# A change to a kernel

A Trainium2 kernel in Tile. Each change is traced through the code before it is run; then its result is given, and at the end why.

## The inputs

From the reference program:

~~~python
D_MODEL = 1024
BATCH = 1
SEQ = 512
DEPTH = 1
SB_HEADS = 8
SB_HEAD_DIM = 64
SB_WIDTH = SB_HEADS * SB_HEAD_DIM
Q_BLOCK = 128
RW_HEADS = 8
RW_HEAD_DIM = 64
RW_WIDTH = RW_HEADS * RW_HEAD_DIM
DECAY_LORA = 64
ICLR_LORA = 64
GATE_LORA = 128
GN_EPS = 64e-5
D_FF = 4 * D_MODEL
PLE_DIM = 256
NORM_EPS = 1e-6
SB_COLS = 3 * SB_WIDTH
RW_COLS = 3 * RW_WIDTH + DECAY_LORA + ICLR_LORA + GATE_LORA
GATE_COLS = 2 * D_MODEL
IN_COLS = SB_COLS + RW_COLS + GATE_COLS
kernel_name = "hybrid_stickbreak_rwkv7_gated_block"
_drawn_inputs = setup_inputs
def setup_inputs(seed: int = 0) -> dict:
    key = jax.random.key(seed)
    ks = jax.random.split(key, 26)
    nrm = lambda k, shape, fan_in: jax.random.normal(k, shape, jnp.float32) * (fan_in ** -0.5)
    gain = lambda k, shape: 1.0 + 0.02 * jax.random.normal(k, shape, jnp.float32)
    L = DEPTH
    return {
        "x": jax.random.normal(ks[0], (BATCH, SEQ, D_MODEL), jnp.float32),
        "p": jax.random.normal(ks[1], (DEPTH, BATCH, SEQ, PLE_DIM), jnp.float32),
        "attn_norm_g": gain(ks[2], (L, D_MODEL)),
        "w_in": nrm(ks[3], (L, D_MODEL, IN_COLS), D_MODEL),
        "shift_mu": jax.random.uniform(ks[4], (L, RW_COLS), jnp.float32, 0.0, 1.0),
        "decay_w0": jax.random.uniform(ks[5], (L, RW_WIDTH), jnp.float32, -3.0, 1.0),
        "decay_w2": 0.5 * nrm(ks[6], (L, DECAY_LORA, RW_WIDTH), DECAY_LORA),
        "iclr_a0": 0.1 * jax.random.normal(ks[7], (L, RW_WIDTH), jnp.float32),
        "iclr_a2": 0.5 * nrm(ks[8], (L, ICLR_LORA, RW_WIDTH), ICLR_LORA),
        "gate_g2": nrm(ks[9], (L, GATE_LORA, RW_WIDTH), GATE_LORA),
        "k_k": 0.85 + 0.02 * jax.random.normal(ks[10], (L, RW_WIDTH), jnp.float32),
        "k_a": gain(ks[11], (L, RW_WIDTH)),
        "r_k": 0.1 * jax.random.normal(ks[12], (L, RW_HEADS, RW_HEAD_DIM), jnp.float32),
        "ln_x_w": gain(ks[13], (L, RW_WIDTH)),
        "ln_x_b": 0.01 * jax.random.normal(ks[14], (L, RW_WIDTH), jnp.float32),
        "w_up_sb": nrm(ks[15], (L, SB_WIDTH, D_MODEL), SB_WIDTH),
        "w_up_rw": nrm(ks[16], (L, RW_WIDTH, D_MODEL), RW_WIDTH),
        "w_out": nrm(ks[17], (L, D_MODEL, D_MODEL), D_MODEL),
        "mlp_norm_g": gain(ks[18], (L, D_MODEL)),
        "w_ff1": nrm(ks[19], (L, D_MODEL, D_FF), D_MODEL),
        "w_ff2": nrm(ks[20], (L, D_FF, D_MODEL), D_FF),
        "ple_norm_g": gain(ks[21], (L, D_MODEL)),
        "w_ple_gate": nrm(ks[22], (L, D_MODEL, D_MODEL), D_MODEL),
        "w_ple_proj": nrm(ks[23], (L, PLE_DIM, D_MODEL), PLE_DIM),
        "final_norm_g": gain(ks[24], (D_MODEL,)),
    }
def setup_inputs(seed=0):
    import zlib
    import numpy as np
    out = dict(_drawn_inputs(seed))
    spreads = {}
    factors = {'attn_norm_g': 4.111,
     'decay_w2': 4.08,
     'iclr_a0': 4.384,
     'k_k': 200.0,
     'k_a': 8.0,
     'ln_x_w': 200.0,
     'ln_x_b': 200.0,
     'mlp_norm_g': 23.814,
     'ple_norm_g': 200.0,
     'final_norm_g': 23.02,
     'p': 16.207,
     'w_ple_gate': 34.358,
     'w_ple_proj': 16.116}
    for name, (base, spread) in spreads.items():
        noise = np.random.default_rng([zlib.crc32(name.encode()), seed]).standard_normal(out[name].shape)
        drawn = base * np.exp(spread * noise) if base else spread * noise
        out[name] = __import__('jax').numpy.asarray(drawn.astype(out[name].dtype))
    for name, factor in factors.items():
        out[name] = (out[name] * factor).astype(out[name].dtype)
    return out
~~~

## The kernel

This version passes the check below. Parts that the changes do not touch are left out, as marked.

~~~python
from contextlib import ExitStack, nullcontext
from itertools import cycle, islice
import numpy as np
import concourse.bass as bass
import concourse.tile as tile
from concourse import mybir
from concourse._compat import with_exitstack
F32 = mybir.dt.float32
F32R = mybir.dt.float32r
BF16 = mybir.dt.bfloat16
AF = mybir.ActivationFunctionType
ALU = mybir.AluOpType
PSUM = bass.MemoryType.PSUM
DRAM = bass.MemoryType.DRAM
P = 128
T = 512
D = 1024
KT = D // P
HP = 4
C = 64
NC = T // C
CP = NC // 2
DECAY = float(np.exp(-0.5))
NORM_EPS = 1e-6
GN_EPS = 64e-5
COLS = {}
# ... lines 27 to 31 left out
NCOLS = _n
U_PLE, U_QKV, U_RW, U_GSB, U_GRW, U_UPSB, U_UPRW, U_OUT, U_FF1, U_FF2, U_GATE = range(11)
UNITS = {U_PLE: 2, U_QKV: 12, U_RW: 14, U_GSB: 8, U_GRW: 8, U_UPSB: 4, U_UPRW: 4, U_OUT: 8, U_FF1: 32, U_FF2: 32, U_GATE: 8}
U_S12, U_S3, U_S4 = range(11, 14)
UBASE = {}
# ... lines 37 to 40 left out
NUNITS = _n
SEVEN = {(1, 2), (2, 0), (2, 2), (3, 0), (3, 2)}
EARLY = (1, 3)
# ... lines 44 to 68 left out
CONSTS, COFF = make_consts()
NCONST = COFF[K_BO]
PADX = 504
PAD = 156
@with_exitstack
def tile_block(ctx: ExitStack, tc: tile.TileContext, xT, xt, pT, wts, lora, cols_d, gfin_d, consts_d, out, dbg=None):
    nc = tc.nc
    act, dve, pool, pe, sync = nc.scalar, nc.vector, nc.gpsimd, nc.tensor, nc.sync
    HALVES = (slice(0, 64), slice(64, 128))
    def r32(ap):
        return ap.bitcast(F32)
    const = ctx.enter_context(tc.tile_pool(name="const", bufs=1))
    wpool = ctx.enter_context(tc.tile_pool(name="wpool", bufs=3))
    dpool = ctx.enter_context(tc.tile_pool(name="dpool", bufs=1, space=DRAM))
    ple_d = dpool.tile([P, T // P, 512], F32, name="ple_d")
    o_sb = dpool.tile([P, HP, T], F32, name="o_sb")
    gates = dpool.tile([P, 2 * KT, T], F32, name="gates")
    upsb = dpool.tile([P, KT, T], F32, name="upsb")
    cst = const.tile([P, NCONST], F32, name="cst")
    cols = const.tile([P, NCOLS], F32, name="cols")
    bones = const.tile([P, P], F32R, name="bones")
    omm = const.tile([P, 14], F32, name="omm")
    const.tile([P, PAD], F32, name="pad")
    st2 = const.tile([P, 6, 4], F32, name="st2")
    lora_w = const.tile([P, 1024], F32, name="lora_w")
    w2a2, g2 = lora_w[:, 0:512], lora_w[:, 512:1024]
    def cc(k, w):
        return cst[:, COFF[k]:COFF[k] + w]
    ident, onesd = cc(K_ID, P), cc(K_ONE, P)
    def col(name, i):
        return cols[:, COLS[name] + i:COLS[name] + i + 1]
    LNEXP = "natural_log_exp_and_others"
# ... lines 101 to 105 left out
    def mixes(hp):
        return [(U_RW, 4 + hp), (U_RW, hp), (U_RW, 8 + hp)]
    FILL = [mixes(1) + [(U_GSB, 0), (U_GSB, 1)], mixes(2) + [(U_GSB, 2), (U_GSB, 3)], mixes(3) + [(U_GSB, 4), (U_GSB, 5)],
# ... lines 109 to 123 left out
    ready, loaded, sums12 = {}, [], {}
    state = {"i": 0, "used": 0, "due": 0}
    AHEAD = 3
    homes = {}
# ... lines 128 to 130 left out
    def unit(i):
        if seq[i][0] == U_FF2:
            return wts[UBASE[U_FF2] + seq[i][1] * 8 + FF2_FROM[seq[i][2]] + seq[i][3]]
        if seq[i][0] == U_S12:
            return wts[UBASE[U_FF1] + seq[i][1] * 8 + seq[i][2] + 4]
        return wts[UBASE[seq[i][0]] + seq[i][1]]
    def load_to(n):
        while len(loaded) < min(n, len(seq)):
            i = len(loaded)
            loaded.append(None)
            if seq[i] not in sources and seq[i][0] not in (U_S3, U_S4):
                loaded[i] = wpool.tile([P, 1024], F32, name="w_raw", bufs=4)
                sync.dma_start(out=loaded[i], in_=unit(i))
    def four_sums(i):
        load_to(i + 1)
        a, b = loaded[i - 1], loaded[i]
        x = sums12[seq[i][1:]] = sP4["pool"].tile([P, 3, 512], F32, name="s124")
        dve.tensor_tensor(out=x[:, 0], in0=b[:, 0:512], in1=b[:, 512:1024], op=ALU.add)
        dve.tensor_tensor(out=x[:, 1], in0=x[:, 0], in1=a[:, 0:512], op=ALU.subtract)
        dve.tensor_tensor(out=b[:, 0:512], in0=a[:, 0:512], in1=b[:, 0:512], op=ALU.subtract)
        dve.tensor_tensor(out=x[:, 2], in0=a[:, 512:1024], in1=x[:, 1], op=ALU.subtract)
    def made(i):
        kind = seq[i][0]
# ... lines 154 to 165 left out
    def fetch_to(n, ahead=0):
        while state["i"] < min(n, len(seq)):
            i = state["i"]
            state["i"] += 1
            load_to(i + 1 + ahead)
            raw = made(i)
            if seq[i] in homes:
                hi, lo = homes[seq[i]]()
            elif seq[i][0] == U_S4:
                hi = wpool.tile([P, 512], F32R, name="w_hi4", bufs=1)
                lo = wpool.tile([P, 512], F32R, name="w_lo4", bufs=1)
            else:
                hi = wpool.tile([P, 1024], F32R, name="w_hi")
                lo = wpool.tile([P, 1024], F32R, name="w_lo")
            with tc.issue_after(state["hx"]) if seq[i] == (U_FF1, 4) else nullcontext():
                state["cast"] = act.copy(out=hi, in_=raw).ins
            dve.tensor_tensor(out=lo, in0=raw, in1=r32(hi), op=ALU.subtract)
            ready.setdefault(seq[i], []).append((hi, lo))
    def weights(*u):
        assert seq[state["used"]] == u, (seq[state["used"]], u)
        state["used"] += 1
        fetch_to(state["used"])
        state["due"] = 3
        return ready[u].pop(0)
    def mm3(ps, w, base, rhs, k, first, last, t=slice(0, T), skip=False):
        hi, lo = w
        xh, xl = rhs
        wh, wl = hi[:, base + k * P:base + (k + 1) * P], lo[:, base + k * P:base + (k + 1) * P]
        pe.matmul(ps, wh, xh[:, k, t], start=first, stop=False, skip_group_check=skip)
        pe.matmul(ps, wh, xl[:, k, t], start=False, stop=False, skip_group_check=skip)
        pe.matmul(ps, wl, xh[:, k, t], start=False, stop=last, skip_group_check=skip)
        step()
    def step():
        state["due"] -= 1
        if state["due"] == 0:
            fetch_to(state["used"] + AHEAD - 1, 1)
    def rows3(ps, w, rhs, tt, k, first, last, cs=slice(0, 512)):
        xh, xl = (r[:, :, tt * P:(tt + 1) * P] for r in rhs)
        for j in range(2):
            wh, wl = (p_.rearrange("p (j f) -> p j f", j=2)[:, j, cs] for p_ in w)
            pe.matmul(ps, xh[:, k + j], wh, start=first and j == 0, stop=False, skip_group_check=True)
            pe.matmul(ps, xh[:, k + j], wl, start=False, stop=False, skip_group_check=True)
            pe.matmul(ps, xl[:, k + j], wh, start=False, stop=last and j == 1, skip_group_check=True)
            step()
    def product(ps, w, rhs, nk=KT, base=0, t=slice(0, T)):
        for k in range(nk):
            mm3(ps, w, base, rhs, k, k == 0, k == nk - 1, t)
    def product_steps(ps, w, rhs):
        for k in range(KT):
            mm3(ps, w, 0, rhs, k, k == 0, k == KT - 1)
            yield
    def split(hi, lo, src):
        act.copy(out=hi, in_=src)
        dve.tensor_tensor(out=lo, in0=src, in1=r32(hi), op=ALU.subtract)
    def sum_squares(pool_, src, k, ssum):
        if k == 0:
            act.activation(out=ssum, in_=src, func=AF.Square)
            return
        sq = pool_.tile([P, T], F32, name="sq", bufs=2)[:, 0:src.shape[-1]]
        act.activation(out=sq, in_=src, func=AF.Square)
        if k == 1:
            dve.scalar_tensor_tensor(out=ssum, in0=sq, scalar=NORM_EPS * D / P, in1=ssum, op0=ALU.add, op1=ALU.add)
        else:
            dve.tensor_tensor(out=ssum, in0=ssum, in1=sq, op=ALU.add)
    def root(r, n, v):
        vi, ri = v.bitcast(mybir.dt.int32), r.bitcast(mybir.dt.int32)
        dve.tensor_scalar(out=ri, in0=vi, scalar1=1, scalar2=None, op0=ALU.logical_shift_right)
        dve.tensor_scalar(out=ri, in0=ri, scalar1=-1.0, scalar2=float(0x5f3759df), op0=ALU.mult, op1=ALU.add)
        for _ in range(3):
            dve.tensor_tensor(out=n, in0=r, in1=r, op=ALU.mult)
            dve.scalar_tensor_tensor(out=n, in0=n, scalar=-0.5, in1=v, op0=ALU.mult, op1=ALU.mult)
            dve.scalar_tensor_tensor(out=r, in0=n, scalar=1.5, in1=r, op0=ALU.add, op1=ALU.mult)
    def newton(r, n, vh, eng):
        eng.tensor_scalar(out=n, in0=r, scalar1=r, scalar2=vh, op0=ALU.mult, op1=ALU.mult)
        return eng.tensor_scalar(out=r, in0=n, scalar1=1.5, scalar2=r, op0=ALU.add, op1=ALU.mult)
    def rsqrt(r, nt, src):
        act.activation(out=r, in_=src, func=AF.Ln)
        act.activation(out=r, in_=r, func=AF.Exp, scale=-0.5)
        square = act.activation(out=nt, in_=r, func=AF.Square)
        dve.scalar_tensor_tensor(out=nt, in0=nt, scalar=-0.5, in1=src, op0=ALU.mult, op1=ALU.mult)
        dve.scalar_tensor_tensor(out=r, in0=nt, scalar=1.5, in1=r, op0=ALU.add, op1=ALU.mult)
        return square
    def rstd_of(pool_, ps, ssum, r=None):
        n = ssum.shape[-1]
        pe.matmul(ps, onesd, ssum, start=True, stop=True)
        if r is None:
            r = pool_.tile([P, T], F32, name="rstd", bufs=2)[:, 0:n]
        nt = pool_.tile([P, T], F32, name="nt", bufs=1)[:, 0:n]
        state["square"] = rsqrt(r, nt, ps)
        return r
    pr = ctx.enter_context(tc.tile_pool(name="pr", bufs=1, side="right"))
    o_rw = pr.tile([P, HP, T], F32, name="o_rw")
    orw = []
    sP = ctx.enter_context(ExitStack())
    pa = sP.enter_context(tc.tile_pool(name="pa", bufs=1))
    psm = ctx.enter_context(tc.tile_pool(name="psm", bufs=2, space=PSUM))
    with ExitStack() as sA:
        h_hi = pa.tile([P, KT, T], F32R, name="h_hi")
        h_lo = pa.tile([P, KT, T], F32R, name="h_lo")
        h = (h_hi, h_lo)
        rs = pa.tile([P, T], F32, name="rs")
        def drive(*parts):
            parts = [list(p_) for p_ in parts]
            todo = [[n, g_, 0] for n, g_ in parts if n]
            while todo:
                t = min(todo, key=lambda x: (x[2] + 0.5) / x[0])
                t[2] += 1
                if next(t[1], "end") == "end":
                    todo.remove(t)
        t12 = pa.tile([P, T], F32, name="t12")
        t13 = pa.tile([P, T], F32, name="t13")
        def mixed(i, dst):
            w = weights(U_RW, i)
            ps = psm.tile([P, T], F32, name="ps_m")
            yield from product_steps(ps, w, h)
            u = pa.tile([P, T], F32, name="u", tag="gg", bufs=2)
            dve.tensor_tensor(out=u, in0=ps, in1=rs, op=ALU.mult)
            act.activation(out=dst, in_=u, func=AF.Copy, scale=omm[:, i:i + 1])
            dve.scalar_tensor_tensor(out=dst[:, 1:T], in0=u[:, 0:T - 1], scalar=col("mu", i),
                                     in1=dst[:, 1:T], op0=ALU.mult, op1=ALU.add)
        mix = {}
        def mixed_unit(i):
            mix[i] = pa.tile([P, T], F32, name="mix", bufs=4)
            yield from mixed(i, mix[i])
        def early_mixes():
            yield from mixed(12, t12)
            yield from mixed(13, t13)
            for u in mixes(0):
                yield from mixed_unit(u[1])
        with ExitStack() as s1:
            p1 = s1.enter_context(tc.tile_pool(name="p1", bufs=2))
            ps1 = s1.enter_context(tc.tile_pool(name="ps1", bufs=2, space=PSUM))
            def ps_z():
                return ps1.tile([P, T], F32, name="ps_z", bufs=5)
            ZB = [0, 512, 1024, 896]
            ZN = [512, 384, 256, 128]
            BANKS = [(0, 512), (512, 512), (1024, 256)]
            warm = p1.tile([P, T], BF16, name="warm", tag="sp")
# ... lines 304 to 308 left out
            ssum = p1.tile([P, T], F32, name="ssum", tag="wl")
            raws = [wpool.tile([P, 1024], F32, name="w_raw", bufs=4) for _ in range(2)]
            first_w = [[wpool.tile([P, 1024], F32R, name=n) for n in ("w_hi", "w_lo")] for _ in range(2)]
            xs_in = {}
            def first_weights(i, part):
                cs = slice(part * 512, part * 512 + 512)
                sync.dma_start(out=raws[i][:, cs], in_=unit(i)[:, cs])
                split(first_w[i][0][:, cs], first_w[i][1][:, cs], raws[i][:, cs])
            def first_x(k):
                x_in = p1.tile([P, 2, T], F32, name="x_in", tag=("sp", "sph", "spl", "wh")[k // 2]) if k % 2 == 0 else xs_in[k - 1][0]
                sync.dma_start(out=x_in[:, k % 2, :], in_=xT[:, k, :])
                xs_in[k] = x_in, x_in[:, k % 2, :]
                act.activation(out=h_hi[:, k, :], in_=xs_in[k][1], func=AF.Copy, scale=col("attn_g", k))
                dve.scalar_tensor_tensor(out=h_lo[:, k, :], in0=xs_in[k][1], scalar=col("attn_g", k), in1=r32(h_hi[:, k, :]),
                                         op0=ALU.mult, op1=ALU.subtract)
            first_weights(0, 0)
            first_x(0)
# ... lines 326 to 332 left out
            loaded.extend(raws)
            state["i"] = 2
            for i in range(2):
                ready[seq[i]] = [tuple(first_w[i])]
# ... lines 337 to 340 left out
            first = p1.tile([P, 4 * P], F32, name="first", tag="sums", bufs=1)
            sync.dma_start(out=first, in_=consts_d[:, NCONST:NCONST + 4 * P])
            tri, neg = (p1.tile([P, P], F32R, name=n, bufs=1) for n in ("tri", "neg"))
            ident_b, caus_b = (p1.tile([P, P], BF16, name=n, bufs=1) for n in ("ident_b", "caus_b"))
            def c1(k):
                return first[:, COFF[k] - NCONST:COFF[k] - NCONST + P]
            heads, late = {}, []
            qls = [[p1.tile([P, T], F32R, name=f"ql{n}{hh}", bufs=1) for hh in range(2)] for n in range(2)]
            for ql in qls:
                for hh in range(2):
                    pool.memset(r32(ql[hh][HALVES[1 - hh]]), 0.0)
            def projected(hp, i, ps):
                if i == 0:
                    t = p1.tile([P, T], F32, name="qT", tag="qkv", bufs=3)
                    dve.scalar_tensor_tensor(out=t, in0=ps, scalar=0.125, in1=rs, op0=ALU.mult, op1=ALU.mult)
                    qq = [p1.tile([P, T], F32R, name=f"qq{hh}") for hh in range(2)]
                    ql = qls[hp % 2]
                    for hh, (sl, ot) in enumerate((HALVES, HALVES[::-1])):
                        act.copy(out=qq[hh][sl], in_=t[sl])
                        pool.tensor_copy(out=qq[hh][ot], in_=t[sl])
                        dve.tensor_tensor(out=ql[hh][sl], in0=t[sl], in1=r32(qq[hh][sl]), op=ALU.subtract)
                    heads[hp] = [qq, ql]
                elif i == 1:
                    t = p1.tile([P, T], F32, name="kT", tag="qkv", bufs=3)
                    dve.tensor_tensor(out=t, in0=ps, in1=rs, op=ALU.mult)
                    kk = [p1.tile([P, T], F32R, name=f"kk{hh}") for hh in range(2)]
# ... lines 367 to 370 left out
                else:
                    t = p1.tile([P, T], F32, name="vT", tag="qkv", bufs=3)
                    dve.tensor_tensor(out=t, in0=ps, in1=rs, op=ALU.mult)
                    late.append([3, hp, t])
            def token_major(hp, t):
                ps = psm.tile([P, T], F32, name="ps_m")
                for j in range(4):
                    pe.transpose(out=ps[:, j * P:(j + 1) * P], in_=t[:, j * P:(j + 1) * P], identity=ident)
                vv = p1.tile([P, 4, 2, 2, 64], F32R, name="vv")
                ps4 = ps.rearrange("p (j h d) -> p j h d", j=4, h=2)
                act.copy(out=vv[:, :, :, 0, :], in_=ps4)
                dve.tensor_tensor(out=vv[:, :, :, 1, :], in0=ps4, in1=r32(vv[:, :, :, 0, :]), op=ALU.subtract)
                heads[hp] += [vv, p1.tile([P, T], F32, name="oo", bufs=1)]
            def projections(hp, which=range(3)):
                for i in which:
                    w = weights(U_QKV, i * 4 + hp)
                    ps = psm.tile([P, T], F32, name="ps_m") if (hp, i) > (1, 0) else ps_z()
                    yield from product_steps(ps, w, h)
                    projected(hp, i, ps)
            BLOCKS = ((2, (2,)), (1, (1, 3)), (0, (0,)))
            def z(zt, j, lo=0, n=None):
                b = 0 if j == 0 else (2 if j == 2 else 1)
                s = ZB[j] - BANKS[b][0] + lo
                n = ZN[j] - lo if n is None else n
                return zt[b][:, s:s + n]
            def scores(hp, hh, got):
                qq, ql, kk = heads[hp][:3]
                sp = p1.tile([P, 1280], F32, name="sp")
                sph = p1.tile([P, 1280], F32R, name="sph")
                spl = p1.tile([P, 1280], F32R, name="spl")
                zt = {}
                got.update(zt=zt, sp=sp, sph=sph, spl=spl)
                for b, js in BLOCKS:
# ... lines 404 to 416 left out
                    if b == 1:
                        sums = p1.tile([P, 512], F32, name="sums", bufs=1)
                        hi, lo = (p1.tile([P, 640], F32R, name=name) for name in ("sums_hi", "sums_lo"))
# ... lines 420 to 430 left out
            def attend(hp, hh, got):
# ... lines 432 to 434 left out
                wh = p1.tile([P, 1280], F32R, name="wh")
                wl = p1.tile([P, 1280], F32R, name="wl")
                ps_o = ps1.tile([P, T], F32, name="ps_o", bufs=1)
                def output(js):
                    for j in js:
                        for part in (wh, wl):
                            pe.matmul(ps_o[:, j * P:T], vv[:, j, hh, :, :].rearrange("p a d -> p (a d)"),
                                      part[:, ZB[j]:ZB[j] + ZN[j]], start=j == 2 and part is wh, stop=j == 0 and part is wl,
                                      skip_group_check=True)
# ... lines 444 to 467 left out
            pss = [psm.tile([P, T], F32, name="ps_m") for _ in range(2)]
# ... lines 469 to 487 left out
            def early():
                for hp in range(1, HP):
                    yield from projections(hp)
                yield from early_mixes()
            def with_late(steps):
                for _ in steps:
                    for l in late[:]:
                        l[0] -= 1
                        if l[0] < 0:
                            late.remove(l)
                            token_major(*l[1:])
                    yield
# ... lines 500 to 502 left out
            NSTEP = 11
# ... lines 504 to 511 left out
        with ExitStack() as s2:
            p2 = s2.enter_context(tc.tile_pool(name="p2", bufs=1))
            ps2 = s2.enter_context(tc.tile_pool(name="ps2", bufs=4, space=PSUM))
            keep = p2.tile([P, T], F32, name="keep", tag="tmp", bufs=5)
# ... lines 516 to 522 left out
            Sb = [p2.tile([P, P], F32, name=f"S{i}") for i in range(6)]
# ... lines 524 to 526 left out
            Z = p2.tile([P, 8, P], F32, name="Z")
            pool.memset(Z, 0.0)
            NBIG, NMID = 9, 3
            def ps_gen():
                return ps2.tile([P, T], F32, name="ps_g", bufs=3)
            lw, lx = (p2.tile([P, 2, T], F32R, name=n, tag="big", bufs=NBIG) for n in ("lw", "lx"))
            lxl = [p2.tile([P, T], F32R, name=f"lxl{i}", tag="tmp", bufs=5) for i in range(2)]
# ... lines 534 to 541 left out
            for hp in range(HP):
                csl = slice(hp * P, (hp + 1) * P)
                for i, (name, got) in enumerate((("w0", cum_), ("a0", a_all))):
# ... lines 545 to 547 left out
                    t = p2.tile([P, T], F32, name=name, bufs=HP)
# ... lines 549 to 553 left out
            def ps_chain():
                return ps2.tile([P, T], F32, name="ps_c", bufs=2)
            def tmp(dt=F32):
                return p2.tile([P, T], dt, name="tmp", bufs=5)
            def head_sums(src):
                sh, sl_ = tmp(F32R), tmp(F32R)
                act.copy(out=sh, in_=src)
                dve.tensor_tensor(out=sl_, in0=src, in1=r32(sh), op=ALU.subtract)
                yield
                ps = ps_gen()
                pe.matmul(ps, bones, sh, start=True, stop=False)
                pe.matmul(ps, bones, sl_, start=False, stop=True)
                return ps
            osb, done = [], []
            def fill(u, i):
# ... lines 569 to 572 left out
                if u == U_UPSB:
                    if not osb:
                        for j in range(2):
                            t = [p2.tile([P, 2, T], F32R, name="osb", tag="big", bufs=NBIG) for _ in range(2)]
# ... lines 577 to 593 left out
                ps = psm.tile([P, T], F32, name="ps_m")
                yield from product_steps(ps, w, h)
                gg = pa.tile([P, T], F32, name="gg", bufs=2)
                dve.tensor_tensor(out=gg, in0=ps, in1=rs, op=ALU.mult)
                sync.dma_start(out=gates[:, i + (KT if u == U_GRW else 0), :], in_=gg)
                if (u, i) == (U_GRW, 7):
                    both = pa.tile([P, 2, HP, T], F32R, name="orw", tag="h_hi")
# ... lines 601 to 603 left out
            def prepare(hp, got):
# ... lines 605 to 607 left out
                gx = p2.tile([P, NC, C + 1], F32, name="gx")
# ... lines 609 to 611 left out
                gc_ = p2.tile([P, NC], F32, name="gc_", bufs=2)
# ... lines 613 to 629 left out
                Q = p2.tile([P, CP, 6, C], F32, name="Q", bufs=2)
                BK = p2.tile([P, NC, 2, C], F32, name="BK", tag="big", bufs=NBIG)
                BK4 = BK.rearrange("p (cp q) s t -> p cp (q s) t", q=2)
                def ct(x):
                    return x.rearrange("p (cp q t) -> p cp q t", cp=CP, q=2)
# ... lines 635 to 652 left out
                bon = p2.tile([P, T], F32, name="bon", bufs=2)
                dve.tensor_tensor(out=bon, in0=ps, in1=v_, op=ALU.mult)
                BKt = p2.tile([P, NC, P], F32, name="BKt", tag="big", bufs=NBIG)
# ... lines 656 to 662 left out
                Vt = p2.tile([P, CP, P], F32, name="Vt", tag="mid", bufs=NMID)
# ... lines 664 to 667 left out
                UV = p2.tile([P, CP, 2, P], F32, name="UV", tag="big", bufs=NBIG)
# ... lines 669 to 671 left out
                MA = p2.tile([P, 8, P], F32, name="MA", tag="big", bufs=NBIG)
# ... lines 673 to 677 left out
                LM = p2.tile([P, 8, 2, C], F32, name="LM", tag="big", bufs=NBIG)
                DE = p2.tile([P, 2, NC, C], F32, name="DE", tag="big", bufs=NBIG)
# ... lines 680 to 701 left out
                LX = p2.tile([P, 8, 2, 32], F32, name="LX")
                X, N = LX[:, :, 0, :], LX[:, :, 1, :]
                own8 = p2.tile([P, 8, 32], F32, name="own8")
                X8 = p2.tile([P, 2, 8, 8], F32, name="X8")
                b8, o8 = (cc(k, 32).rearrange("p (o t) -> p o t", o=1) for k in (K_B8, K_O8))
                s8 = cc(K_S8, 8)
                QUADS = [slice(r * 32, r * 32 + 32) for r in range(4)]
                def times(left, slots):
                    rhs = LX[:, :, slots, :]
                    n = rhs.shape[2]
                    ps = ps_gen()[:, 0:8 * n * 32].rearrange("p (k s x) -> p k s x", k=8, s=n)
                    for k in range(8):
                        for rows in QUADS:
                            last = pe.matmul(ps[rows, k], left[rows, k, :], rhs[rows, k], start=True, stop=True)
                    got.setdefault("inverse", last)
                    return ps
                def transposed(src):
                    t = p2.tile([P, 8, 32], F32, name="LB", bufs=2)
                    dve.transpose(out=t, in_=src)
                    return t
# ... lines 722 to 735 left out
                tc.add_manual_dep(product_.ins, beside.ins.name,
# ... lines 737 to 751 left out
                LB = transposed(N)
                yield
                ps = times(LB, slice(0, 2))
                LB = transposed(ps[:, :, 1])
# ... lines 756 to 789 left out
                UV0 = p2.tile([P, CP, 2, C], F32, name="UV0", tag="mid", bufs=NMID)
                W = p2.tile([P, CP, 2, C], F32, name="W", tag="mid", bufs=NMID)
# ... lines 792 to 806 left out
            def scan(hp, got, following):
                csl = slice(hp * P, (hp + 1) * P)
                Q, DE, UV, UV0, BKt, gc_, bon = (got[n] for n in ("Q", "DE", "UV", "UV0", "BKt", "gc_", "bon"))
                y = p2.tile([P, CP, P], F32, name="y", tag="gn", bufs=2)
                S = None
                psy = [ps_chain() for _ in range(2)]
                for c in range(NC):
# ... lines 814 to 824 left out
                    if c < NC - 1:
                        gc = gc_[:, c:c + 1]
                        ps = ps2.tile([P, T], F32, name="ps_s", bufs=1)
# ... lines 828 to 832 left out
                        else:
                            Sg = p2.tile([P, C], F32, name="Sg", bufs=4)
# ... lines 835 to 838 left out
                        S = Sn
# ... lines 840 to 851 left out
                st = p2.tile([P, 4, 8], F32, name="st", bufs=2)
                def each(i):
                    return st[:, i, :].rearrange("p (j o) -> p j o", o=1).broadcast_to([P, 8, C])
                dve.tensor_reduce(out=st[:, 0, :], in_=y3, axis=mybir.AxisListType.X, op=ALU.add)
                dve.scalar_tensor_tensor(out=y3, in0=each(0), scalar=-1.0 / C, in1=y3, op0=ALU.mult, op1=ALU.add)
                sq = p2.tile([P, CP, P], F32, name="sq2", tag="gn", bufs=2)
# ... lines 858 to 866 left out
                yf = p2.tile([P, T], F32, name="yf", tag="gn", bufs=2)
# ... lines 868 to 875 left out
            def filling(units):
                for u in units:
                    yield from fill(*u)
# ... lines 879 to 886 left out
    px = ctx.enter_context(tc.tile_pool(name="px", bufs=1, side="right"))
    TT = T // P
    xs = px.tile([P, TT, D], F32, name="xs")
    hx = [px.tile([P, KT, T], F32R, name=f"hx{i}") for i in range(2)]
    px.tile([P, PADX], F32, name="padx")
    pins = pr.tile([P, 2, 2, T], F32R, name="pins", tag="o_rw")
    pin = [pins[:, i] for i in range(2)]
    COLHALF = (slice(0, 512), slice(512, D))
    ps4 = ctx.enter_context(tc.tile_pool(name="ps4", bufs=6, space=PSUM))
    banks = cycle((psm, psm) + (ps4,) * 6)
    def ps_main():
        return next(banks).tile([P, T], F32, name="ps_m")
    def by_token(u, i, rhs, half):
        pss = [ps_main() for _ in range(TT)]
        for kk in range(4):
            w = weights(u, i + half * 4 + kk)
            for tt in range(TT):
                rows3(pss[tt], w, rhs, tt, kk * 2, kk == 0, kk == 3)
        return pss
    def gained(gname, half, src):
        for kp in range(KT // 2):
            ps = ps_main().rearrange("p (j t) -> p j t", j=2)
            for j in range(2):
                for t in range(2):
                    k = kp * 2 + j
                    pe.transpose(out=ps[:, j, t * P:(t + 1) * P], in_=src[:, half * 2 + t, k * P:(k + 1) * P], identity=ident)
            for j in range(2):
                k = kp * 2 + j
                t2 = slice(half * 256, half * 256 + 256)
                last = act.activation(out=hx[0][:, k, t2], in_=ps[:, j], func=AF.Copy, scale=col(gname, k)).ins
                dve.scalar_tensor_tensor(out=hx[1][:, k, t2], in0=ps[:, j], scalar=col(gname, k), in1=r32(hx[0][:, k, t2]),
                                         op0=ALU.mult, op1=ALU.subtract)
        return last
    def embeddings(tts, w, dst):
        for tt in tts:
            ps = ps_main()
            rows3(ps, w, pin, tt, 0, True, True)
            act.copy(out=dst(tt), in_=ps)
    def norm_of(pool_, name):
        st = pool_.tile([P, 3, TT], F32, name=name)
        sq = pool_.tile([P, D], F32, name="sqj", tag="T2a")
        for tt in range(TT):
            act.activation(out=sq, in_=xs[:, tt, :], func=AF.Square, accum_out=st[:, 0, tt:tt + 1])
        dve.tensor_scalar(out=st[:, 0, :], in0=st[:, 0, :], scalar1=1.0 / D, scalar2=NORM_EPS, op0=ALU.mult, op1=ALU.add)
        root(st[:, 1, :], st[:, 2, :], st[:, 0, :])
        return st[:, 1, :]
    with ExitStack() as s3:
        p3 = s3.enter_context(tc.tile_pool(name="p3", bufs=1))
        mg = [pa.tile([P, KT, T], F32R, name="mg0", tag="h_lo"), p3.tile([P, KT, T], F32R, name="mg1")]
        for tt in range(TT):
            sync.dma_start(out=xs[:, tt, :], in_=xt[:, tt, :])
        praw = p3.tile([P, 2, T], F32, name="praw")
        sync.dma_start(out=praw, in_=pT)
        for m in range(8):
            early = {0: ("mix", "mix"), 1: ("mix", "mix"), 2: ("gg", "gg")}.get(m)
            ga, gb = (pa.tile([P, T], F32, name=n, tag=early[j], bufs=4 if early[j] == "mix" else 2) if early else
                      p3.tile([P, T], F32, name=n, bufs=3) for j, n in enumerate(("ga", "gb")))
            sync.dma_start(out=ga, in_=upsb[:, m, :])
            sync.dma_start(out=gb, in_=gates[:, KT + m, :])
            with tc.issue_after(state["norm"].ins):
                last = act.activation(out=gb, in_=gb, func=AF.Sigmoid)
            if m == 7:
                with tc.issue_after(last.ins):
                    state["load"] = act.preload_act_table_set(LNEXP)
            if m % 2 == 0:
                w = weights(U_UPRW, m // 2)
# ... lines 953 to 958 left out
        wo = [[p3.tile([P, 1024], F32R, name=f"wo{kk}{i}") for i in range(2)] for kk in range(3)]
        for kk in range(3):
            homes[(U_OUT, 4 + kk)] = lambda kk=kk: wo[kk]
        xsc = pa.tile([P, TT, D], F32, name="xsc", tag="h_hi")
        def taken(ps, tt, half):
            xb = xs[:, tt, COLHALF[half]]
            dve.tensor_tensor(out=xb, in0=ps, in1=xb, op=ALU.add)
            sq = p3.tile([P, T], F32, name="sqx", bufs=2)
            act.activation(out=sq, in_=xb, func=AF.Square, accum_out=st2[:, half, tt:tt + 1])
            if half == 0:
                a, ah = st2[:, 0, tt:tt + 1], st2[:, 2, tt:tt + 1]
                dve.tensor_scalar(out=a, in0=a, scalar1=1.0 / D, scalar2=NORM_EPS, op0=ALU.mult, op1=ALU.add)
                dve.tensor_scalar(out=ah, in0=a, scalar1=-0.5, scalar2=None, op0=ALU.mult)
        def scaled(tt):
            a, b, ah, vh, r, n = (st2[:, i, tt:tt + 1] for i in range(6))
            with tc.issue_after(state["load"].ins):
                act.activation(out=r, in_=b, func=AF.Ln, scale=1.0 / D, bias=a)
            act.activation(out=r, in_=r, func=AF.Exp, scale=-0.5)
            dve.tensor_scalar(out=vh, in0=b, scalar1=-0.5 / D, scalar2=ah, op0=ALU.mult, op1=ALU.add)
            newton(r, n, vh, dve)
            state["scaled"] = act.activation(out=xsc[:, tt], in_=xs[:, tt], func=AF.Copy, scale=r).ins
        pss = by_token(U_OUT, 0, mg, 0)
        for tt in range(TT):
            taken(pss[tt], tt, 0)
        ws = [weights(U_OUT, 4 + kk) for kk in range(4)]
        for tt in range(TT):
# ... lines 985 to 991 left out
        w = weights(U_PLE, 0)
        state["due"] = 0
        pss = []
        for tt in range(TT):
            pss.append(ps_main())
            rows3(pss[tt], w, pin, tt, 0, True, True)
        def set_aside(tt, t):
            act.copy(out=t, in_=pss[tt])
            sync.dma_start(out=ple_d[:, tt, :], in_=t)
        set_aside(0, pa.tile([P, T], F32, name="pl", tag="mix", bufs=4))
        state["hx"] = gained("mlp_g", 1, xsc)
    sP.close()
    sM = ctx.enter_context(ExitStack())
    p4 = sM.enter_context(tc.tile_pool(name="p4", bufs=1))
    HT = T // 2
    sP4["pool"] = p4
    pt = sM.enter_context(tc.tile_pool(name="pt", bufs=1, side="right"))
    tb = [pt.tile([P, 4, 4, HT], F32R, name=f"tb{i}") for i in range(2)]
    fA2 = [p4.tile([P, 4, 2, HT], F32R, name=f"fA2{i}") for i in range(2)]
    fS = [p4.tile([P, 4, 4, HT], F32R, name=f"fS{i}") for i in range(2)]
    def part(two, j):
        return [t[:, :, j] for t in two]
    fA11s = pr.tile([P, 2, 4, HT], F32R, name="fA11", tag="o_rw")
    fA11 = [fA11s[:, i] for i in range(2)]
    LEFT = (fA11, part(fA2, 0), part(fS, 1), part(fS, 0), part(fS, 3), part(fS, 2), part(fA2, 1))
    def minus(out, a, b):
        dve.tensor_tensor(out=out, in0=a, in1=b, op=ALU.subtract)
    def plus(out, a, b):
        dve.tensor_tensor(out=out, in0=a, in1=b, op=ALU.add)
    pair = {}
    def rows_of():
        return p4.tile([P, 4, HT], F32, name="r", bufs=2)
    def operands(kp, r, a11=True):
        a, b, c, d = (r[:, i] for i in range(4))
        sums = const.tile([P, 4, HT], F32, name="sums", tag="lora_w")
        if a11:
            split(fA11[0][:, kp], fA11[1][:, kp], c)
        split(fA2[0][:, kp], fA2[1][:, kp], r[:, 0:2])
        minus(sums[:, 3], c, d)
        plus(sums[:, 0], d, b)
        minus(sums[:, 1], sums[:, 0], c)
        minus(sums[:, 2], a, sums[:, 1])
        split(fS[0][:, kp], fS[1][:, kp], sums)
    def squared(ps, kp, upper):
        if not upper:
            pair["r"] = rows_of()
        r = pair["r"]
        own = r[:, 0:2] if upper else r[:, 2:4]
        own = own.rearrange("p j t -> p (j t)")
        act.activation(out=own, in_=ps, func=AF.Relu)
        act.activation(out=own, in_=own, func=AF.Square)
        if not upper and kp == 3:
            split(fA11[0][:, kp], fA11[1][:, kp], r[:, 2])
        if upper:
            operands(kp, r, kp < 3)
    def right_sums():
        def b(i, k, t):
            return r32(hx[i][:, k * 4:k * 4 + 4, t * HT:t * HT + HT])
        def parts(n):
            act.copy(out=tb[0][:, n], in_=t)
            yield
            dve.tensor_tensor(out=tb[1][:, n], in0=t, in1=r32(tb[0][:, n]), op=ALU.subtract)
        def difference(k, t, k2, t2):
            minus(x, b(0, k, t), b(0, k2, t2))
            plus(x, x, b(1, k, t))
            minus(x, x, b(1, k2, t2))
        t = p4.tile([P, 3, 512], F32, name="tsum", tag="s124").rearrange("p s x -> p (s x)")[:, 0:1024]
        x = t = t.rearrange("p (k t) -> p k t", k=4)
        difference(0, 1, 0, 0)
        yield from parts(0)
        minus(x, b(0, 1, 1), x)
        plus(x, x, b(1, 1, 1))
        yield from parts(1)
        minus(x, b(0, 1, 0), x)
        plus(x, x, b(1, 1, 0))
        yield from parts(3)
        difference(1, 1, 0, 1)
        yield from parts(2)
    def block_product(ps, w, base, rhs, first):
        for k in range(4):
            mm3(ps, w, base, rhs, k, first and k == 0, k == 3, slice(0, HT), True)
    TA, TB = slice(0, HT), slice(HT, T)
    def seven(qd, kp):
        def right(k, t):
            return [h[:, k * 4:k * 4 + 4, t] for h in hx]
        def sums_(n):
            return [t[:, n] for t in tb]
        r = rows_of()
        X, Y, W, Z = (ps_main()[:, 0:HT] for _ in range(4))
        w = weights(U_FF1, qd * 8 + kp)
        block_product(X, w, 0, right(0, TA), True)
        act.copy(out=r[:, 2], in_=X)
        block_product(Y, w, 512, right(1, TA), True)
        dve.tensor_tensor(out=r[:, 2], in0=Y, in1=r[:, 2], op=ALU.add)
        w = weights(U_S12, qd, kp)
# ... lines 1087 to 1093 left out
        w = weights(U_S4, qd, kp)
        block_product(W, w, 0, right(1, TB), False)
        dve.tensor_tensor(out=r[:, 3], in0=W, in1=r[:, 3], op=ALU.add)
        block_product(X, w3, 0, sums_(2), False)
# ... lines 1098 to 1102 left out
    def early_sums(qd, p_):
        def block(n, i, where):
            sync.dma_start(out=where, in_=wts[UBASE[U_FF2] + qd * 8 + i + p_])
            return where
        b11 = blocks["T2", p_] = p4.tile([P, 1024], F32, name=f"B11{'ab'[p_]}")
        b12 = blocks["T3", p_] = p4.tile([P, 1024], F32, name=f"B12{'ab'[p_]}")
        block("B12", 4, b12)
        b22 = block("B22", 6, wpool.tile([P, 1024], F32, name="w_raw", bufs=4))
        block("B11", 0, b11)
        minus(b12, b22, b12)
        plus(b11, b12, b11)
    for qd in range(4):
        for p_ in range(2):
            for i, n in ((2, "T2"), (4, "T3")):
                sources[U_FF2, qd, i, p_] = lambda n=n, p_=p_: blocks[n, p_]
            for i in (3, 6):
                changed[U_FF2, qd, i, p_] = lambda t, p_=p_: minus(t, t, blocks["T2", p_])
    def seventh(qd, i, pss):
        op = LEFT[i]
        first, last = pss is None, True
        pss = pss or [ps_main() for _ in range(2)]
        for p_ in range(2):
            w = weights(U_FF2, qd, i, p_)
            for t2 in range(2):
                rows3(pss[t2], w, op, t2, p_ * 2, first and p_ == 0, p_ == 1)
        return pss
    def to_x(pss, th, half):
        for t2 in range(2):
            xb = xs[:, th * 2 + t2, COLHALF[half]]
            dve.tensor_tensor(out=xb, in0=pss[t2], in1=xb, op=ALU.add)
    right = right_sums()
    MORE = ((0, 1), (0, 4), (0, 5), (0, 6), (1, 0))
    def more(*where):
        if where in MORE:
            next(right, None)
    for qd in range(4):
        for kp in range(4):
# ... lines 1140 to 1143 left out
            else:
                for m in (kp, kp + 4):
# ... lines 1146 to 1148 left out
                    if qd == 0 and m == 0:
                        with tc.issue_after(state["cast"]):
                            pls = [p4.tile([P, 2, T], F32, name="pl", tag="r", bufs=2) for _ in range(2)]
# ... lines 1152 to 1155 left out
        V = seventh(qd, 0, None)
        to_x(V, 0, 0)
        to_x(seventh(qd, 1, None), 0, 0)
        V = seventh(qd, 2, V)
        to_x(V, 0, 1)
        more(qd, 4)
        W = seventh(qd, 3, None)
        to_x(W, 1, 1)
        V = seventh(qd, 4, V)
        to_x(V, 1, 1)
        more(qd, 5)
        W = seventh(qd, 5, W)
        to_x(W, 0, 1)
        more(qd, 6)
        V = seventh(qd, 6, V)
        to_x(V, 1, 0)
    pins = pr.tile([P, 2, 2, T], F32R, name="pins2", tag="o_rw")
    praw = p4.tile([P, 2, T], F32, name="praw2", tag="r", bufs=2)
# ... lines 1174 to 1177 left out
    p4 = ctx.enter_context(tc.tile_pool(name="p5", bufs=1))
    wg = [p4.tile([P, 4, 1024], F32R, name=f"wg{i}") for i in range(2)]
    for kk in range(4):
        homes[(U_GATE, 4 + kk)] = lambda kk=kk: [t[:, kk, :] for t in wg]
    ple = p4.tile([P, TT, D], F32, name="ple")
    sync.dma_start(out=ple[:, :, COLHALF[0]], in_=ple_d)
    gfin = p4.tile([P, D], F32, name="gfin")
# ... lines 1185 to 1190 left out
    s4 = p4.tile([P, TT, 4], F32, name="s4")
    r4 = p4.tile([P, 4, TT], F32, name="r4")
    def gated(ps, tt, cs, i, own=False, behind=None):
        n = ps.shape[-1]
        t = p4.tile([P, T], F32, name="t4", bufs=3)[:, 0:n]
        s_ = act.activation(out=t, in_=ps, func=AF.Sigmoid, scale=r3[:, tt:tt + 1])
        with tc.issue_after(behind) if behind else nullcontext():
            dve.tensor_tensor(out=t, in0=t, in1=ple[:, tt, cs], op=ALU.mult)
        dve.tensor_tensor(out=xs[:, tt, cs], in0=xs[:, tt, cs], in1=t, op=ALU.add)
        sq = p4.tile([P, T], F32, name="sq4", bufs=2)[:, 0:n]
# ... lines 1201 to 1204 left out
        else:
            last = act.activation(out=sq, in_=xs[:, tt, cs], func=AF.Square, accum_out=sum_)
        return s_.ins, last.ins
    fin = [p4.tile([P, D], F32, name="fin", bufs=TT) for _ in range(TT)]
    def with_gain(tt, cs):
        dve.tensor_tensor(out=fin[tt][:, cs], in0=xs[:, tt, cs], in1=gfin[:, cs], op=ALU.mult)
    def mean(tt, eng):
        v, vh = r4[:, 0, tt:tt + 1], r4[:, 3, tt:tt + 1]
        a, b = s4[:, tt, 0:1], s4[:, tt, 1:2]
        eng.tensor_scalar(out=v, in0=b, scalar1=a, scalar2=1.0 / D, op0=ALU.add, op1=ALU.mult)
        eng.tensor_scalar(out=vh, in0=b, scalar1=a, scalar2=-0.5 / D, op0=ALU.add, op1=ALU.mult)
        return v, vh
    def root_of(tt, v, vh, eng):
        r, n = (r4[:, i, tt:tt + 1] for i in (1, 2))
        vi, ri = v.bitcast(mybir.dt.int32), r.bitcast(mybir.dt.int32)
        dve.tensor_scalar(out=ri, in0=vi, scalar1=1, scalar2=None, op0=ALU.logical_shift_right)
        dve.tensor_scalar(out=ri, in0=ri, scalar1=-1.0, scalar2=float(0x5f3759df), op0=ALU.mult, op1=ALU.add)
        for _ in range(3):
            last = newton(r, n, vh, eng)
        return r, last.ins
    def first_scaled(tt, r, n):
        last = act.activation(out=fin[tt][:, 0:n], in_=fin[tt][:, 0:n], func=AF.Copy, scale=r)
        sync.dma_start(out=out[:, tt, 0:n], in_=fin[tt][:, 0:n])
        return last.ins
    def others_scaled(tt, r, n):
        dve.tensor_scalar(out=fin[tt][:, n:D], in0=fin[tt][:, n:D], scalar1=r, scalar2=None, op0=ALU.mult)
        sync.dma_start(out=out[:, tt, n:D], in_=fin[tt][:, n:D])
    pss = by_token(U_GATE, 0, hx, 0)
    for tt in range(TT):
        gated(pss[tt], tt, COLHALF[0], 0)
        dve.tensor_scalar(out=s4[:, tt, 0:1], in0=s4[:, tt, 0:1], scalar1=NORM_EPS * D, scalar2=None, op0=ALU.add)
        with_gain(tt, COLHALF[0])
    ws = [weights(U_GATE, 4 + kk) for kk in range(4)]
    def rest(tt, cs):
        ps = ps_main()
        for kk in range(4):
            rows3(ps[:, cs], ws[kk], hx, tt, kk * 2, kk == 0, kk == 3, cs)
        return ps[:, cs], tt, slice(512 + cs.start, 512 + cs.stop)
    before = None
    for tt in range(TT - 1):
        part = rest(tt, slice(0, 512))
        s_, _ = gated(*part, 1)
        with tc.issue_after(s_):
            if before:
                first_scaled(*before)
# ... lines 1250 to 1252 left out
        before = tt, r, 512
# ... lines 1254 to 1257 left out
    first_ = first_scaled(*before)
    with tc.issue_after(first_):
        s_, sq_ = gated(*parts[1], 2, own=True)
    with tc.issue_after(s_):
        act.preload_act_table_set(LNEXP)
        r, n = (r4[:, i, tt:tt + 1] for i in (1, 2))
        sum_ = s4[:, tt, 2:3]
        act.activation(out=r, in_=sum_, func=AF.Ln, scale=1.0 / D, bias=v)
        act.activation(out=r, in_=r, func=AF.Exp, scale=-0.5)
    with tc.issue_after(sq_):
        dve.scalar_tensor_tensor(out=vh, in0=sum_, scalar=-0.5 / D, in1=vh, op0=ALU.mult, op1=ALU.add)
        others_scaled(*before)
# ... lines 1270 to 1276 left out
    def feat(x):
        return np.ascontiguousarray(x.T.reshape(-1, P, T).transpose(1, 0, 2))
    def units(w):
        k, m = w.shape
        return w.reshape(k // P, P, m // P, P).transpose(2, 1, 0, 3).reshape(m // P, P, k)
    def grouped(w):
        u = units(w)
        n = 1024 // u.shape[2]
        return u.reshape(-1, n, P, u.shape[2]).transpose(0, 2, 1, 3).reshape(-1, P, 1024)
    def rows(w):
        k, m = w.shape
        return w.reshape(k // 256, 2, P, m // 512, 512).transpose(3, 0, 2, 1, 4).reshape(-1, P, 1024)
# ... lines 1289 to 1314 left out
def kernel(**inputs):
    import concourse.bacc as bacc
    from concourse.bass_utils import run_bass_kernel_spmd
    arrays = layout(inputs)
    nc = bacc.Bacc("TRN2", target_bir_lowering=False, num_devices=1, dynamic_dma_scratch_size=2048)
    args = [nc.dram_tensor(n, v.shape, mybir.dt.from_np(v.dtype), kind="ExternalInput").ap() for n, v in arrays.items()]
    args.append(nc.dram_tensor("out_0_dram", (P, T // P, D), F32, kind="ExternalOutput").ap())
    with tile.TileContext(nc) as tc:
        tile_block(tc, *args)
    r = run_bass_kernel_spmd(nc, [arrays], core_ids=[0])
    got = r.results[0]["out_0_dram"]
    return np.ascontiguousarray(got.transpose(1, 0, 2)).reshape(1, T, D)
~~~

## The check

Each version is built for the chip and then run in the instruction-level simulator with its race detector on. The run must end, and the outputs must be finite and agree with the reference within bounds. A version can fail by a data race, a semaphore race, a deadlock, NaN or inf, wrong values, a read of memory that it has not written, or a refusal by the build. The simulator fills memory that was never written with NaN and refuses most reads of bytes that still belong to an earlier tile. Tile gives a tile its slot at its first write; tiles of one tag take their slots in the order in which the code first writes them, while other ready work may be reordered; a deadlock over slots is found when the kernel is built. The race detector takes semaphore waits and drains, with what follows from them, as order. Queue order serves between TensorE's matmuls and transposes, except in the row-tile case below; on another engine it does not order a compute instruction's write after an earlier compute instruction's read, whatever the distance. It also counts as data races, when nothing orders them, two engines on one PSUM bank and 32-partition quadrant, reads included; two matmuls from different row tiles of one tiling mode into one bank and quadrant; and two Pool instructions in which different Q7 cores both read or both write the same 16 partitions, the cores being counted from each operand's start partition. A wait on an engine's compute instruction covers its earlier compute instructions. Most reads of SBUF or PSUM bytes last written under another tensor's name are refused, padding included.

## Change 1, to the kernel above

~~~diff
--- before.py
+++ after.py
@@ -1131,7 +1131,7 @@
             xb = xs[:, th * 2 + t2, COLHALF[half]]
             dve.tensor_tensor(out=xb, in0=pss[t2], in1=xb, op=ALU.add)
     right = right_sums()
-    MORE = ((0, 1), (0, 4), (0, 5), (0, 6), (1, 0))
+    MORE = ((0, 4), (0, 4), (0, 5), (0, 6), (1, 0))
     def more(*where):
         if where in MORE:
             next(right, None)
~~~

### Trace

1. The diff has one hunk. It alters the tuple `MORE`: the entry `(0, 1)` becomes a second `(0, 4)`. It touches the points at which the generator `right = right_sums()` is advanced, and so the writes of `tb0` and `tb1` (each `[P, 4, 4, HT]`, F32R) and of `tsum` (tag `s124` in `p4`). No shape, pool, PSUM bank or semaphore is named in the hunk.

2. How does a duplicate entry act? `more` reads `if where in MORE: next(right, None)`. Membership is a yes or no test, so the doubled `(0, 4)` gives one `next` per call of `more(0, 4)`, not two. The set of places that advance falls from five to four: (0,4), (0,5), (0,6), (1,0).

3. How many advances does the generator need? `parts(n)` does `act.copy(out=tb[0][:, n], in_=t)`, then `yield`, then the subtract into `tb[1][:, n]`. It is used in the order n = 0, 1, 3, 2, which makes four yields. Run by hand:
   - advance 1: `difference(0, 1, 0, 0)`, copy to tb0[0];
   - advance 2: subtract to tb1[0], two ops on x, copy to tb0[1];
   - advance 3: subtract to tb1[1], two ops, copy to tb0[3];
   - advance 4: subtract to tb1[3], `difference(1, 1, 0, 1)`, copy to tb0[2];
   - advance 5: subtract to tb1[2], end.
   Five advances are needed, and the old `MORE` had exactly five entries.

4. Where are the calls? `more(qd, 4)`, `more(qd, 5)` and `more(qd, 6)` are printed after `seventh` 2, 4 and 5. The calls for (0,1) and (1,0) must lie in the left-out lines of the `for kp` loop, most plausibly with `(qd, kp)`. Those lines are not seen. If they also passed an `m` of 4 to 6, extra advances would exist; the exact match of five entries to five advances speaks against that.

5. With four advances, taken at qd 0 after `seventh` 2, 4 and 5 and then at (1,0), the generator stops suspended after the copy to tb0[2]. The line `dve.tensor_tensor(out=tb[1][:, n], ...)` with n = 2 is never issued. Is there another writer of tb1[2]? The only printed uses of `tb` are the allocation, `parts` and `sums_`. No printed line drains `right` afterwards.

6. Is tb1[2] read? `SEVEN` holds (1,2), (2,0), (2,2), (3,0) and (3,2). In `seven`, the printed line `block_product(X, w3, 0, sums_(2), False)` passes `[t[:, 2] for t in tb]`. `mm3` then issues `pe.matmul(ps, wh, xl[:, k, t], ...)` with xl = tb1[:, 2], for k = 0 to 3 and HT = 256 columns. At (1,2), the first such trip, 4 × 256 × 4 = 4096 bytes per partition that nobody wrote under this name are read. Tile adds no wait, because no writer was traced.

7. What do those bytes hold? `pt` opens on the right side after `sP.close()`, beyond `pr` and `px`. Earlier pools such as `p1`, `p2` and `p3` may have used that range; the full layout cannot be summed from the printed lines. Stale bytes give a refused read, and untouched ones hold NaN. Either way the operand is unwritten memory.

8. Do the other slices and the `s124` slot stay sound? tb0[0..3], tb1[0], tb1[1] and tb1[3] are all written by (1,0), ahead of (1,2). `tsum` is now first written at (0,4), still before any `s124` tile that `four_sums` would need for (1,2). Its last traced access is the copy at (1,0), so its release follows that and no cycle over the slot arises. `hx` is complete before qd 0 and is not rewritten by printed lines in this span, so starting late reads the same values.

9. Weighing: the only fault found is the missing fifth advance, certain on every schedule unless an unseen call advances the generator again. The build has a legal operand and no new allocation, so it should go through. The forecast is that the run will stop at the first `sums_(2)` product of `seven(1, 2)`, on a read of the unwritten low half in `tb1`.

Verdict before the run: it reads memory that it has not written, or goes out of bounds (chance of passing: 4 in 100).

### Result

The version read memory that it had not written, or went out of bounds.

~~~text
RuntimeError: Attempt to read data for sbuf tensor tb1_5125 (id: 591) accessed memory that's potentially conflicting with
  - wo21_4713 (line 959, id: 561)
~~~

## Trying a fix

Steps 2 to 6 found this fault. `tb1_5125` (id 591) is `tb[1]`, whose slice 2 stays unwritten; `wo21_4713` (id 561, line 959) is `wo[2][1]` of the closed `p3`, the earlier owner that step 7 allowed for. `more` must honour each listed entry.

~~~diff
--- before.py
+++ after.py
@@ -1134,5 +1134,5 @@
     MORE = ((0, 4), (0, 4), (0, 5), (0, 6), (1, 0))
     def more(*where):
-        if where in MORE:
+        for _ in range(MORE.count(where)):
             next(right, None)
     for qd in range(4):
~~~

`MORE.count((0, 4))` is 2, so the four places give five advances and the last one, at (1, 0), writes `tb1[2]` before `seven(1, 2)`. The first advance now follows `seventh` 2, with the second directly behind it; the order inside the generator is unchanged and Tile orders the reuse of `tsum`. No tile is added. The small risk left is a slot order over `s124` that rests on unseen lines. Chance of passing: 94 in 100.

The patched version passed the check.

The run confirms that the version with the count in `more` passes; it was not run on a chip. It cures the fault: `tb[1][:, 2]` gets its subtract, and both `(0, 4)` entries now count. The change's later start of the generator is kept. That the call at (1, 0) comes before `seven(1, 2)` rests on left-out lines, and the passing run agrees with it. The slot risk over `s124`, which the forecast rested on unseen lines, did not show.

## Why change 1 failed

The rule that decides the case comes from the check: most reads of bytes that still belong to an earlier tile are refused. Before the change, five distinct entries in `MORE` gave the five advances, so the subtract after the last `yield` was issued before the first `sums_(2)` product.

That the refused read is this matmul on slice 2 is likely, since the message names neither.

By the code a chip would be harmed too: the product would take leftover bytes as its low half (not run).

The trace in hindsight. Step 3 decided it: five advances counted against the four that step 2 left, followed in step 6 to the unwritten slice. Step 4 rested on left-out lines for the calls of (0, 1) and (1, 0), and step 5 on there being no unseen drain; the failing run settles that no unseen advance filled the gap in time. Step 7 left open stale bytes or untouched ones, and the message settles stale. The patched version bears the count out: the fifth advance was enough to pass.

To carry over. When a change edits the places at which a generator is advanced, count the advances that the calls really make before a value is read against the advances needed to issue the write of that value, including any work after the last yield. Under a membership test a repeated entry adds no advance.
